# A change to a kernel

A Trainium2 kernel in raw Bass. Each change is traced through the code before it is run; then its result is given, and at the end why.

## The inputs

From the reference program:

~~~python
D_MODEL = 1024
BATCH = 1
SEQ = 512
DEPTH = 2
D_RNN = 1024
RNN_BLOCKS = 16
RNN_BLOCK = D_RNN // RNN_BLOCKS
CONV_WIDTH = 4
LRU_C = 8.0
N_HEADS = 16
QK_NOPE = 64
QK_ROPE = 32
V_HEAD = 64
Q_LORA = 384
KV_LORA = 256
ROPE_THETA = 10000.0
Q_BLOCK = 128
D_MIX = N_HEADS * V_HEAD
IN_WIDTH = 2 * D_RNN + Q_LORA + KV_LORA + QK_ROPE + 2 * D_MIX
D_FF = 3 * D_MODEL
FFN_CONV_WIDTH = 3
ALPHA = (2 * DEPTH) ** 0.25
BETA = (8 * DEPTH) ** -0.25
EPS = 1e-6
NEG_INF = -1e30
HY_WIDTH = D_MODEL // 4
HY_GROUPS = 4
ATT_WIDTH = D_MODEL // 2
ATT_HEADS = 4
ATT_HEAD_DIM = ATT_WIDTH // (2 * ATT_HEADS)
POOL_WINDOWS = (2, 4, 8, 16)
POOL_WIDTH = D_MODEL - HY_WIDTH - ATT_WIDTH
POOL_GROUP = POOL_WIDTH // len(POOL_WINDOWS)
IN_WIDTH_2 = 3 * HY_WIDTH + 3 * ATT_WIDTH + POOL_WIDTH
ROPE_THETA_2 = 500000.0
ROPE_DIM = ATT_HEAD_DIM // 4
HY_EMB = 33
HY_BANDS = (HY_EMB - 1) // 2
HY_FILTER_HIDDEN = 64
HY_DECAY_TARGET = 1e-2
HY_FAST_DECAY = 0.3
HY_SLOW_DECAY = 1.5
HY_SHIFT = 0.0
def setup_inputs(seed=0):
    out = dict(first_inputs(seed))
    for name, value in second_inputs(seed + 1).items():
        if name != "x":
            out[name + "_2"] = value
    return out
def setup_inputs(seed=0):
    import zlib
    import numpy as np
    out = dict(_drawn_inputs(seed))
    spreads = {}
    factors = {'gx_b': 8.0,
     'ga_b': 27.099,
     'q_norm_g': 8.0,
     'kv_norm_g': 8.0,
     'ffn_conv_b': 3.672,
     'hy_conv_b_2': 3.948,
     'hy_fb1_2': 6.194,
     'hy_freq1_2': 5.392,
     'hy_fb2_2': 4.656,
     'hy_freq2_2': 5.101,
     'att_lq1_2': 7.924,
     'att_lk1_2': 5.522,
     'att_lk2_2': 11.13,
     'att_subln_g_2': 3.466,
     'pool_b_2': 7.706,
     'pool_scale_2': 4.454,
     'moe_bgc_2': 7.952,
     'moe_bgf_2': 25.298,
     'ple_bg_2': 26.165,
     'att_lq2_2': 4.401}
    for name, (base, spread) in spreads.items():
        noise = np.random.default_rng([zlib.crc32(name.encode()), seed]).standard_normal(out[name].shape)
        drawn = base * np.exp(spread * noise) if base else spread * noise
        out[name] = jnp.asarray(drawn.astype(out[name].dtype))
    for name, factor in factors.items():
        out[name] = (out[name] * factor).astype(out[name].dtype)
    return out
~~~

## The kernel

This version passes the check below. Parts that the changes do not touch are left out, as marked.

~~~python
from contextlib import ExitStack
import numpy as np
import concourse.bass as bass
from concourse import mybir
F32 = mybir.dt.float32
F32R = mybir.dt.float32r
I32 = mybir.dt.int32
ALU = mybir.AluOpType
ACT = mybir.ActivationFunctionType
AXX = mybir.AxisListType.X
ds = bass.ds
P = 128
S = 512
D = 1024
# ... lines 15 to 22 left out
FC = FF // P
# ... lines 24 to 27 left out
SPLIT = 2
# ... lines 29 to 39 left out
DOWN_PER = FC // 8
# ... lines 41 to 59 left out
    at, out = 0, {}
# ... lines 61 to 67 left out
CST, NCST = columns([("ident", P), ("mask", P), ("invf", 1), ("sign", 1)])
class Count:
    def __init__(self, sem):
        self.sem, self.n, self.off = sem, 0, 0
# ... lines 72 to 74 left out
    def now(self):
        return self.off + self.n
    def step(self, eng, ins):
        self.inc(ins)
        eng.wait_ge(self.sem, self.now())
# ... lines 80 to 92 left out
    def at(self, name, kb, shape, dt=F32):
        size = int(np.prod(shape[1:])) * 4
        off = self.base + int(kb * 1024)
        assert off + size <= self.end, (name, off + size - self.end)
        return self.nc.alloc_sbuf_tensor_at(name, shape, dt, offset=off)
class Shared:
    def __init__(self, nc, mem, ps):
        self.ps = ps
# ... lines 101 to 103 left out
        self.wh = mem.at("wh", 48, [P, SPLIT, 8, P], F32R)
        self.wl = mem.at("wl", 56, [P, SPLIT, 8, P], F32R)
# ... lines 106 to 110 left out
        self.cst = mem.at("cst", 204.625, [P, NCST])
# ... lines 112 to 114 left out
def split_unit(g, nc, sem, sh, slot, split_slot, n, apart=None):
# ... lines 116 to 139 left out
        g.wait_ge(sem["unit_done"], n + 1)
# ... lines 141 to 160 left out
def three(nc, out, wh, wl, xh, xl, first, last, **kw):
    nc.tensor.matmul(out, wh, xh, start=first, stop=False, **kw)
    nc.tensor.matmul(out, wh, xl, start=False, stop=False, **kw)
    return nc.tensor.matmul(out, wl, xh, start=False, stop=last, **kw)
def unit_products(pe, nc, sem, sh, xh, xl, bank, n, parity, first=True, last=True, ready=None, order=range(8), apart=None):
    pe.wait_ge(sem["w_split"], n + 1)
    wh, wl = apart or (sh.wh[:, parity, :, :], sh.wl[:, parity, :, :])
# ... lines 168 to 170 left out
        mm = three(nc, bank, wh[:, k, :], wl[:, k, :], xh[:, k, :], xl[:, k, :],
                   first and k == order[0], last and k == order[-1])
    mm.then_inc(sem["unit_done"], 1)
def two_units(pe, nc, sem, sh, xh, xl, banks, n, parity, ready, order=tuple(range(C8)), at_first=1):
# ... lines 175 to 182 left out
                mm.then_inc(sem["unit_done"], 1)
def counts(layer, per_layer):
    def at(name, value):
        return value + layer * per_layer[name]
    return at
def shifted_norm(nc, sem, sh, r, z0, x0, t0, ident, ones_c, ones_d, eps, eps_copy, gain, shift, sqb, sqa, za, tk, of_x):
    ps, z, xh, xl = sh.ps, sh.z, sh.xh, sh.xl
# ... lines 190 to 192 left out
    delta, square, var, std, rstd, part = (tk[:, n, :] for n in range(6))
# ... lines 194 to 314 left out
    ps, z = sh.ps, sh.z
    ps_bias, ps_sums, ps_sq, ps_sq7, ps_delta = ps[:, 7, 256:256 + C8], ps[:, 1, 0:4 * C8], ps[:, 3, 0:4], ps[:, 2, 0:4], ps[:, 4, :]
    delta, square, var, std, rstd, part = (tk[:, n, :] for n in range(6))
# ... lines 318 to 381 left out
    ps, z, xh, xl = sh.ps, sh.z, sh.xh, sh.xl
# ... lines 383 to 388 left out
        V = nc.vector
# ... lines 390 to 418 left out
def first_block(nc, mem, sh, d_x, d_pos, d_cst, d_w, d_gw, d_par, d_par2):
    with ExitStack() as ctx:
        ps, xh, xl = sh.ps, sh.xh, sh.xl
        at = mem.at
# ... lines 423 to 449 left out
        tmp = at("tmp", 196, [P, 2, S])
        rope = at("rope", 200, [P, S])
        pars = [at("par_0", 202, [P, NPAR1]), at("par_1", 205.6875, [P, NPAR1])]
        cst, ones_d, eps, par2, tk, apart_next = sh.cst, sh.ones_d, sh.eps, sh.par2, sh.tk, sh.apart
# ... lines 454 to 473 left out
        sem, sem_range = sems(nc, ctx, names)
# ... lines 475 to 478 left out
        def col(layer, name, k=0):
            return one(pars[layer], k + PAR1[name][0])
        SCORE_BANK, SCORE_AT = (0, 0, 1, 2), (0, P, 0, 0)
        PB_AT = (7 * P, 8 * P, 4 * P, 0)
# ... lines 483 to 500 left out
        ident = cst[:, CST["ident"][0]:CST["ident"][0] + P]
# ... lines 502 to 510 left out
        with nc.Block() as block:
# ... lines 512 to 583 left out
            def _(pe):
                pe.sem_inc(sem["unit_done"], SPLIT)
                for layer in range(DEPTH):
# ... lines 587 to 610 left out
                    def values(c):
                        n = U_V + c
                        pe.wait_ge(sem["w_split"], at("w_split", n + 1))
                        for t in range(4):
# ... lines 615 to 619 left out
                            for k in range(KVC):
                                wh, wl = (w[:, n % 2, 4 * k:4 * k + 4, :].rearrange("p a b -> p (a b)") for w in (sh.wh, sh.wl))
                                mm = three(nc, ps[:, v_bank(t), :], lat_h[:, k, tok], lat_l[:, k, tok], wh, wl,
                                           k == 0, k == KVC - 1)
                            mm.then_inc(sem["unit_done" if t == 3 else "v_mm"], 1)
# ... lines 625 to 646 left out
                        mm.then_inc(sem["unit_done" if half else "q_mm"], 1)
# ... lines 648 to 660 left out
                            mm.then_inc(sem["unit_done"], 1)
# ... lines 662 to 685 left out
                    def weigh(p):
                        pe.wait_ge(sem["pt_ready"], at("pt_ready", 6 * p + 6))
                        for j in range(4):
                            for i in range(2):
                                h = 2 * p + i
                                mm = nc.tensor.matmul(ps[64 * i:64 * i + 64, 5, j * P:S], vals[:, j, h * VH:h * VH + VH],
                                                      pt[:, i, PT_KEYS[j]:PT_KEYS[j] + (4 - j) * P], start=(j == 0), stop=(j == 3),
                                                      skip_group_check=True)
# ... lines 694 to 776 left out
                    for m in range(C8):
                        if m >= 4:
                            pe.wait_ge(sem["z_ready"], at("z_ready", C8 + m - 3))
                        for q in range(DOWN_PER):
                            if m == 0:
                                pe.wait_ge(sem["ff_done"], at("ff_done", HEAD + FC * (q + 1) // DOWN_PER))
                            unit(ps[:, m % 4, :], U_DOWN + m * DOWN_PER + q, (m * DOWN_PER + q) % 2,
                                 hid_h[:, q * 8:q * 8 + 8, :], hid_l[:, q * 8:q * 8 + 8, :],
                                 first=q == 0, last=q == DOWN_PER - 1)
# ... lines 786 to 808 left out
                        act.wait_ge(sem["unit_done"], at("unit_done", SPLIT + u + 1))
# ... lines 810 to 834 left out
                        act.wait_ge(sem["unit_done"], at("unit_done", SPLIT + U_X + m + 1))
# ... lines 836 to 852 left out
                                act.wait_ge(sem["unit_done"], at("unit_done", SPLIT + U_V + c + 1))
# ... lines 854 to 861 left out
                        act.wait_ge(sem["unit_done"], at("unit_done", SPLIT + g_unit(m) + 1))
# ... lines 863 to 865 left out
                            act.wait_ge(sem["unit_done"], at("unit_done", SPLIT + qk_unit(h // 2) + 1))
# ... lines 867 to 905 left out
                        act.wait_ge(sem["unit_done"], at("unit_done", SPLIT + gate_unit(p, 0) + 1))
                        nc.scalar.activation(tb[:, :], ps[:, 6, :], ACT.Tanh, scale=0.5).then_inc(sem["gb_sig"], 1)
                        evac_pt(h + 1)
                        act.wait_ge(sem["unit_done"], at("unit_done", SPLIT + gate_unit(p, 1) + 1))
# ... lines 910 to 925 left out
                                act.wait_ge(sem["unit_done"], at("unit_done", SPLIT + f * 2 + (U_UP + half + 1)))
# ... lines 927 to 942 left out
            def _(dve):
# ... lines 944 to 956 left out
                ang, n, r = angles[upper, 0, :], angles[upper, 1, :], angles[upper, 2, :]
# ... lines 958 to 966 left out
                for layer in range(DEPTH):
# ... lines 968 to 1063 left out
                            dve.wait_ge(sem["unit_done"], at("unit_done", SPLIT + qk_unit(h // 2) + 1))
# ... lines 1065 to 1091 left out
                    def normalise_rows(h):
# ... lines 1093 to 1095 left out
                        for b in ORDER:
                            rows = pb[:, h % 2, PB_AT[b]:PB_AT[b] + (b + 1) * P]
# ... lines 1098 to 1143 left out
                    def do(ins):
                        step.step(dve, ins)
# ... lines 1146 to 1150 left out
                            dve.wait_ge(sem["unit_done"], at("unit_done", SPLIT + u0 + (m + 1) * per_tile))
# ... lines 1152 to 1178 left out
HW, AW, PW = D // 4, D // 2, D // 4
AHEADS = 4
HYC, AC, PC = HW // P, AW // P, PW // P
LN_EPS = 1e-5
FH = 64
FEMB = 33
EXPERTS, GROUPS, DE = 16, 4, 256
# ... lines 1186 to 1191 stand in the diff
ROWS_E = EXPERTS * P
# ... lines 1193 to 1199 left out
V_QK = V_POOL + PC
# ... lines 1201 to 1209 stand in the diff
PAR2, NPAR2 = columns([("hw", 9 * HYC), ("hb", 3 * HYC), ("fb1", 1), ("fr1", 1), ("fb2", 1), ("fr2", 1),
                       ("bias", HYC), ("lq1", 1), ("lq2", 1), ("lk1", 1), ("lk2", 1), ("lam0", 1), ("lam1", 1),
                       ("sub_g", 1), ("pool_b", PC), ("pool_s", PC), ("in_g", C8), ("in_b", C8), ("ln1_g", C8),
                       ("ln1_b", C8), ("ple_b", C8), ("rbias", 20), ("fw1", FH), ("fw2", FH), ("fw3", 2 * HW),
                       ("poolw", PC * P), ("router", C8 * 20)])
CST2, NCST2 = columns([("ident", P), ("out_g", C8), ("out_b", C8)])
RT, NRT = columns([("tri", P), ("iota", P), ("base", EXPERTS), ("over", EXPERTS), ("tile", TILES), ("tok", 8),
                   ("spare", TILES - EXPERTS), ("first", 4)])
TAB, NTAB = columns([("z", S), ("win", 4 * HW), ("trig", 2 * S), ("icnt", PC * S)])
# ... lines 1219 to 1222 left out
PER2 = {"w_split": U2, "unit_done": U2, "z_ready": C8, "x_ready": 2 * C8, "xa_ready": 2 * C8, "par_in2": 16, "tab_in": 32,
# ... lines 1224 to 1231 stand in the diff
        "picks": 1, "rank_mm": 1, "slot_mm": 1, "slots": 1, "spare_ready": 1, "idx_ready": 1, "half_ready2": 1, "xrow_mm": 8,
# ... lines 1233 to 1240 left out
def second_block(nc, mem, sh, sems_before, d_cst, d_tab, d_w, first_unit, d_par, d_p, d_pw, d_rt, d_eu, d_ed, xrows, ypicks, out):
    with ExitStack() as ctx:
        ps, z, xh, xl = sh.ps, sh.z, sh.xh, sh.xl
        at_ = mem.at
# ... lines 1245 to 1249 left out
        win = at_("win", 76, [P, 4, HW])
        hy = at_("hy", 80, [P, 3 * HYC, S])
# ... lines 1252 to 1257 left out
        icnt = at_("icnt", 132, [P, PC, S])
        emb = at_("emb", 136, [P, S])
# ... lines 1260 to 1268 stand in the diff
        spec = at_("spec", 172, [P, 8, S])
# ... lines 1270 to 1310 left out
        fold = at_("fold", 165, [P, 20])
# ... lines 1312 to 1314 left out
        hid = at_("hid", 192, [P, 2, S])
        tmp = at_("tmp2", 196, [P, 2, S])
        cst = at_("cst2", 204.625, [P, NCST2])
# ... lines 1318 to 1320 left out
        lamt = at_("lamt", 207, [P, 8])
# ... lines 1322 to 1325 left out
        za = at_("za2", 154, [P, S])
# ... lines 1327 to 1333 stand in the diff
                 "rt_in", "xrow_mm", "xrow_evac", "xrow_out", "xg_in0", "xg_in1", "xgt_mm", "xgt_lo", "xgt_hi",
# ... lines 1335 to 1337 left out
        sem, sem_range = sems(nc, ctx, names)
        def chunk(t, k):
            return t[:, k, :] if isinstance(k, int) else t[:, ds(k, 1), :]
        def col(name, k=0, n=1, rows=P):
            at_ = PAR2[name][0] + k
            return par[0:rows, at_:at_ + n]
        def con(name, k=0, n=None):
            at_, w = CST2[name]
            return cst[:, at_ + k:at_ + k + (w if n is None else n)]
        ident = con("ident")
        def turn_bank(j):
# ... lines 1349 to 1359 stand in the diff
        LAST_FIRST = (6, 7, 0, 1, 2, 3, 4, 5)
        entry = entry_norm(nc, sem, sh, sh.cst[:, 0:P], par, PAR2["in_g"][0], PAR2["in_b"][0], tk1)
        norms = [shifted_norm(nc, sem, sh, layer, (1 + layer) * C8, (1 + 2 * layer) * C8, layer * C8, ident, ones_c[:, :], ones_d[:, :],
                              eps[:, 0:1], eps[:, 2:3], lambda k: col("ln1_g", k), lambda k: col("ln1_b", k),
                              sqb, sqa[:, :], za[:, :], tk1, False) for layer in range(DEPTH)]
        nc.all_engine_barrier(sems_to_clear=range(min(sem_range.start, sems_before.start), max(sem_range.stop, sems_before.stop)))
        with nc.Block() as block:
            @block.sync
            def _(sp):
                for layer in range(DEPTH):
# ... lines 1370 to 1375 left out
                    sp.dma_start(icnt[:, :, :], d_tab[:, a:a + w].rearrange("p (a n) -> p a n", a=PC)).then_inc(sem["tab_in"], 16)
                    def load_up(j):
                        b, row = j % EW_BUFS, layer * ROWS_E + j * P
                        sp.dma_start(ew[:, b, 0:EW_UP], d_eu[row:row + P, :]).then_inc(sem[f"ew_up{b}"], 16)
                    def load_down(j):
                        b, row = j % EW_BUFS, layer * ROWS_E + j * P
# ... lines 1382 to 1389 left out
                    sp.wait_ge(sem["s_mm2"], at("s_mm2", 4 * AHEADS))
                    load_ple(early_p[:, :, :], early_w[:, :, :].rearrange("p a b -> p (a b)"), 0)
                    stream_units(sp, sem, sh.ring, d_w, first_unit, layer * U2 + V_OUT + 2, layer * U2 + V_PLEG)
                    sp.wait_ge(sem["unit_done"], at("unit_done", SPLIT + V_PLEG))
# ... lines 1394 to 1418 left out
                    for c in range(4):
                        for q in range(2):
                            row = (4 * q + c) * P
                            sp.dma_start(yg[:, 2 * c + q, :], ypicks[row:row + P, :]).then_inc(sem[f"yg_in{c}"], 16)
# ... lines 1423 to 1428 left out
            def _(g):
# ... lines 1430 to 1434 left out
                for layer in range(DEPTH):
                    at = counts(layer, PER2)
# ... lines 1437 to 1459 stand in the diff
                    split_apart(g, nc, sem, sh, u0 + V_OUT + SPLIT, apart_out)
                    split = u0 + V_OUT + 1 + SPLIT
                    for m in range(C8 - 1):
                        upto = u0 + V_OUT + m + 1 + SPLIT
# ... lines 1464 to 1526 left out
            def _(pe):
                pe.sem_inc(sem["unit_done"], SPLIT)
                for layer in range(DEPTH):
                    at = counts(layer, PER2)
                    T = nc.tensor
                    def unit(bank, n, parity, rh=xh, rl=xl, **kw):
                        unit_products(pe, nc, sem, sh, rh, rl, bank, at("w_split", n), parity, **kw)
                    def flat(w, n, half):
                        return w[:, n % 2, half * 4:half * 4 + 4, :].rearrange("p a b -> p (a b)")
                    if layer == 0:
                        entry[0](pe)
                    two_units(pe, nc, sem, sh, xh, xl, (ps[:, 6, :], ps[:, 7, :]), at("w_split", V_POOL), 0, at("x_ready", 0),
                              **({"order": LAST_FIRST, "at_first": 2} if layer else {}))
# ... lines 1540 to 1546 stand in the diff
                            pe.wait_ge(sem["cos_done"], at("cos_done", n - 3))
                        unit(ps[:, n % 4, :], V_QK + n, n % 2, apart=apart if n == 0 else None)
                        if n == 0:
                            pe.wait_ge(sem["par_in2"], at("par_in2", 16))
                            pe.wait_ge(sem["tab_in"], at("tab_in", 32))
                            pe.wait_ge(sem["pool_in"], at("pool_in", PC))
                            T.matmul(ps[0:FH, 6, :], col("fw1", 0, FH, FEMB), emb[0:FEMB, :],
                                     start=True, stop=True).then_inc(sem["f_mm"], 1)
                            pe.wait_ge(sem["lam_prod"], at("lam_prod", 1))
                            pe.wait_ge(sem["consts"], 2)
                            pe.wait_ge(sem["cst_in2"], 16)
                            T.matmul(ps[:, 7, 0:2], ones[:, :], lamt[:, 0:2], start=True, stop=True).then_inc(sem["lam_mm"], 1)
                        if n == 3:
                            pe.wait_ge(sem["sine"], at("sine", 1))
                            pe.wait_ge(sem["lam_exp"], at("lam_exp", 1))
# ... lines 1562 to 1568 left out
                    for q in range(AC):
# ... lines 1570 to 1579 left out
                        mm.then_inc(sem["unit_done"], 1)
                    def hyena_unit(j):
# ... lines 1582 to 1587 left out
                        if j >= HY_EARLY:
                            pe.wait_ge(sem["spec_evac"], at("spec_evac", 2 * NF - 5 + j))
                        unit(ps[:, 6 + j % 2, :], hy_unit(j), hy_unit(j) % 2)
                    def values_out():
# ... lines 1592 to 1626 stand in the diff
                        if n >= 2:
                            pe.wait_ge(sem["p_ready2"], at("p_ready2", 2 * (n - 1)))
# ... lines 1629 to 1636 left out
                        mm.then_inc(sem["s_mm2"], 1)
                    def turn(n):
# ... lines 1639 to 1641 left out
                        else:
                            pe.wait_ge(sem["pool_done"], at("pool_done", PC))
# ... lines 1644 to 1675 left out
                        pe.wait_ge(sem["pool_y"], at("pool_y", n + 1))
                        T.matmul(ps[:, 4 + n, :], col("poolw", n * P, P), pacc[:, n, 0:S], start=True, stop=True
                                 ).then_inc(sem["poolm_mm"], 1)
# ... lines 1679 to 1706 left out
                                mm.then_inc(sem["unit_done"], 1)
# ... lines 1708 to 1711 left out
                    pe.wait_ge(sem["hy_done"], at("hy_done", 1))
                    out_pair((0,))
                    turn_out(AHEADS - 1)
                    pe.wait_ge(sem["hy_done"], at("hy_done", 2))
# ... lines 1716 to 1798 left out
                    def expert_up(j):
# ... lines 1800 to 1802 left out
                        for u in range(UP_PARTS):
# ... lines 1804 to 1807 left out
                            for i in range(2):
                                k, part = 2 * u + i, slice(i * S, i * S + S)
# ... lines 1810 to 1859 left out
            def _(act):
                for layer in range(DEPTH):
# ... lines 1862 to 1872 left out
                        act.wait_ge(sem["unit_done"], at("unit_done", SPLIT + hy_unit(j) + 1))
# ... lines 1874 to 1880 left out
                        act.wait_ge(sem["unit_done"], at("unit_done", SPLIT + V_POOL + n + 1))
                        A(pool[:, n, PADW:PADW + S], ps[:, 6 + n, :], ACT.Copy).then_inc(sem["pool_in"], 1)
                    for n in range(2 * AC):
                        act.wait_ge(sem["unit_done"], at("unit_done", SPLIT + V_QK + n + 1))
                        A(qk[:, n, :], ps[:, n % 4, :], ACT.Copy, scale=0.125 if n < AC else 1.0).then_inc(sem["proj_evac2"], 1)
                        if n == 1:
                            act.wait_ge(sem["lam_mm"], at("lam_mm", 1))
                            A(lamt[:, 2:4], ps[:, 7, 0:2], ACT.Exp).then_inc(sem["lam_exp"], 1)
# ... lines 1889 to 1892 left out
                    def stack_high(h):
# ... lines 1894 to 1897 left out
                        if h == 3:
                            act.wait_ge(sem["st_lo"], at("st_lo", 3))
                            act.wait_ge(sem["s_mm2"], at("s_mm2", 4))
# ... lines 1901 to 1905 left out
                        A(kb[64:P, :], qk[64:P, AC + h, :], ACT.Copy).then_inc(sem["st_hi"], 1)
# ... lines 1907 to 1909 left out
                    act.wait_ge(sem["unit_done"], at("unit_done", SPLIT + V_V + AC))
                    for t in range(4):
# ... lines 1912 to 1923 stand in the diff
                          ).then_inc(sem["vt_hi"], 1)
# ... lines 1925 to 1932 left out
                    def evac_at(n):
# ... lines 1934 to 1936 left out
                        A(att[:, n % 2, :], ps[:, 4, :], ACT.Copy).then_inc(sem["at_ready"], 1)
                    def head_out(n):
# ... lines 1939 to 1943 left out
                        A(osb[:, h % 2, b, :], ps[:, 5, 0:P], ACT.Copy, scale=r).then_inc(sem["o_sc"], 1)
# ... lines 1945 to 1950 left out
                        if n == 3:
                            act.wait_ge(sem["norm_raw"], at("norm_raw", 1))
                            A(lamt[:, 6:8], lamt[:, 6:8], ACT.Sqrt, bias=eps[:, 1:2]).then_inc(sem["norm_std"], 1)
                    hy_tile(0)
                    act.wait_ge(sem["norm_mm"], at("norm_mm", 1))
                    A(lamt[:, 6:8], ps[:, 7, 0:2], ACT.Copy).then_inc(sem["norm_raw"], 1)
# ... lines 1957 to 1959 left out
                    for n in range(4 * AHEADS):
                        evac_at(n)
                        if n + 2 < 4 * AHEADS:
# ... lines 1963 to 1965 left out
                        if n == VT_AT:
# ... lines 1967 to 1978 stand in the diff
                    for m in range(C8):
# ... lines 1980 to 1982 left out
                        if m == 2:
                            act.wait_ge(sem["p_in"], at("p_in", 32))
                            A(early_ph[:, :, :], early_p[:, :, :], ACT.Copy, scale=0.5).then_inc(sem["pt_hi"], 1)
                            A(early_wh[:, :, :], early_w[:, :, :], ACT.Copy).then_inc(sem["pt_hi"], 1)
                    def ple_evac(m):
                        act.wait_ge(sem["pq_mm"], at("pq_mm", m + 1))
                        A(spec[:, m, :], ps[:, PLE_BANK[m], :], ACT.Copy).then_inc(sem["pq_evac"], 1)
# ... lines 1990 to 1995 left out
                    A(pT_h[:, :, :], pT[:, :, :], ACT.Copy, scale=0.5).then_inc(sem["pt_hi"], 1)
                    A(late_wh[:, :, :], late_w[:, :, :], ACT.Copy).then_inc(sem["pt_hi"], 1)
# ... lines 1998 to 2006 left out
                        act.wait_ge(sem["unit_done"], at("unit_done", SPLIT + V_PLEG + m + 1))
# ... lines 2008 to 2069 left out
                    for i, k in enumerate(LAST_FIRST):
                        if i % 4 == 0:
                            act.wait_ge(sem["xt_mm"], at("xt_mm", 7 + i // 4))
                        if layer + 1 < DEPTH:
                            g_, b_ = col("in_g", k), col("in_b", k)
                            A(xh[:, k, :], ps[:, k, :], ACT.Identity, scale=g_, bias=b_)
                        else:
                            g_, b_ = con("out_g", k, 1), con("out_b", k, 1)
# ... lines 2078 to 2080 left out
            def _(dve):
                step = Count(sem["dve_step2"])
                dve.sem_inc(sem["z_ready"], C8)
                for layer in range(DEPTH):
                    at = counts(layer, PER2)
                    V = nc.vector
                    def do(ins):
                        step.step(dve, ins)
# ... lines 2089 to 2116 left out
                    def pooling(n):
# ... lines 2118 to 2120 left out
                        for half in range(2):
# ... lines 2122 to 2127 left out
                            rows = slice(64 * half, 64 * half + 64)
                            do(V.tensor_tensor(pacc[rows, n, 0:S], cur[rows, lo:lo + S], icnt[rows, n, :], ALU.mult))
                        V.tensor_tensor(pacc[:, n, 0:S], pacc[:, n, 0:S], src[:, PADW:PADW + S], ALU.subtract
                                        ).then_inc(sem["pool_y"], 1)
# ... lines 2132 to 2159 left out
                            dve.wait_ge(sem["lam_exp"], at("lam_exp", 1))
# ... lines 2161 to 2172 left out
                            dve.wait_ge(sem["s_mm2"], at("s_mm2", 4))
# ... lines 2174 to 2184 left out
                    for w, op in ((0, ALU.add), (2, ALU.subtract)):
                        cols = slice(w * HW, w * HW + HW)
# ... lines 2187 to 2189 left out
                    def values_low(c):
                        dve.wait_ge(sem["vt_hi"], at("vt_hi", c + 1))
                        cols = slice(HW + c * P, HW + c * P + P)
                        V.tensor_tensor(rhs3_l[:, :, cols], ps[:, 6 + c, :].rearrange("p (t e) -> p t e", e=P), rhs3_h[:, :, cols],
                                        ALU.subtract).then_inc(sem["vt_ready"], 1)
                    def pool_out(n):
                        dve.wait_ge(sem["poolm_mm"], at("poolm_mm", n + 1))
                        do(V.tensor_scalar(tmp[:, n, :], ps[:, 4 + n, :], col("pool_b", n), col("pool_s", n), ALU.add, ALU.mult))
                        split(tmp[:, n, :], mix_h[:, HYC + AC + n, :], mix_l[:, HYC + AC + n, :], "pool_done")
                    def row_max(n):
                        dve.wait_ge(sem["s_mm2"], at("s_mm2", n + 1))
                        V.reduce_max(small[:, n % 2, 2:4], ps[:, 2 * (n % 2):2 * (n % 2) + 2, :], AXX, negate=True
                                     ).then_inc(sem["nmax2"], 1)
                    def difference(n):
                        dve.wait_ge(sem["p_ready2"], at("p_ready2", 2 * n + 2))
                        sm, r = small[:, n % 2, :], recips(n)
                        do(V.reciprocal(r, sm[:, 4:6]))
# ... lines 2207 to 2212 stand in the diff
                        V.tensor_tensor(osb[:, h % 2, :, :], osb[:, h % 2, :, :],
                                        headv[:, h % 2, 4:8].unsqueeze(2).to_broadcast([P, 4, P]), ALU.mult
                                        ).then_inc(sem["o_nrm"], 1)
                    def att_out(h):
                        dve.wait_ge(sem["ot_mm"], at("ot_mm", h + 1))
                        V.tensor_scalar(tmp[:, h % 2, :], ps[:, 4, :], lamt[:, 5:6], None, ALU.mult).then_inc(sem["ot_taken"], 1)
                        dve.wait_ge(sem["ot_taken"], at("ot_taken", h + 1))
                        split(tmp[:, h % 2, :], mix_h[:, HYC + h, :], mix_l[:, HYC + h, :], "att_done")
                    def hyena_out():
                        dve.wait_ge(sem["att_done"], at("att_done", AHEADS - 1))
# ... lines 2223 to 2229 stand in the diff
                    stack_low(2)
# ... lines 2231 to 2233 left out
                    for n in range(PC):
# ... lines 2235 to 2238 left out
                    for n in range(4 * AHEADS):
# ... lines 2240 to 2251 left out
                        if n == VT_AT:
                            values_low(0)
                            values_low(1)
                        if n == 5:
                            dve.wait_ge(sem["norm_std"], at("norm_std", 1))
# ... lines 2257 to 2263 stand in the diff
                    do(V.memset(router[:, :, 20:32], 0.0))
                    do(V.tensor_tensor(fold[:, :], ident[:, 0:20], ident[:, 32:52], ALU.add))
                    for g in (64, 96):
                        do(V.tensor_tensor(fold[:, :], fold[:, :], ident[:, g:g + 20], ALU.add))
                    V.tensor_copy(router[:, :, 0:20], col("router", 0, C8 * 20).rearrange("p (k n) -> p k n", n=20)
                                  ).then_inc(sem["router_ready"], 1)
                    norm = norms[layer][1]
                    for m in range(C8):
                        if m == 4:
# ... lines 2273 to 2276 left out
                            V.tensor_tensor(early_wl[:, :, :], early_w[:, :, :], early_wh[:, :, :], ALU.subtract).then_inc(sem["pt_lo"], 1)
                        norm.before(dve, do, m)
                        dve.wait_ge(sem["unit_done"], at("unit_done", SPLIT + V_OUT + m + 1))
                        norm.add(dve, do, m, ps[:, (m + 2) % 4, :])
                    norm.normalise(dve, do)
                    V.tensor_scalar(half_b[:, :], col("ple_b", 0, C8), 0.5, None, ALU.mult).then_inc(sem["half_ready2"], 1)
# ... lines 2283 to 2302 left out
                        do(V.tensor_tensor(oh, oh, con_rt("first").unsqueeze(1).to_broadcast([P, 4, 4]), ALU.mult))
# ... lines 2304 to 2381 left out
                    for q in range(2):
                        part = slice(4 * q, 4 * q + 4)
# ... lines 2384 to 2487 left out
        ps = ctx.enter_context(nc.psum_tensor("ps", [P, 8, S], F32))
        mem = Memory(nc)
        sh = Shared(nc, mem, ps)
# ... lines 2491 to 2506 left out
def _first_layout(a):
    out = {}
    w1, gw, par = [], [], []
    for l in range(DEPTH):
# ... lines 2511 to 2539 left out
        up = _units(a["w_up"][l]).reshape(2, FC, P, 1024).transpose(1, 0, 2, 3).reshape(2 * FC, P, 1024)
        w1 += [up, _units(a["w_down"][l])]
        par.append(np.concatenate([_cols(a[n][l]) for n in (
            "conv_w", "conv_b", "gx_b", "ga_b", "lru_lambda", "q_norm_g", "kv_norm_g", "ln1_g", "ln1_b", "ln2_g",
            "ln2_b", "ffn_conv_w", "ffn_conv_b")], 1))
# ... lines 2545 to 2549 left out
    cst = np.zeros((P, NCST), np.float32)
    cst[:, :P] = np.eye(P)
    cst[:, P:2 * P] = np.where(np.arange(P)[None, :] > np.arange(P)[:, None], -1e30, 0.0)
    half = ROPE // 2
# ... lines 2554 to 2557 left out
def _rows(v, rows=P):
    v = np.asarray(v, np.float32)
    v = v.reshape(v.shape[0], -1)
    return np.concatenate([v, np.zeros((P - v.shape[0], v.shape[1]), np.float32)], 0)
def _wide_units(w):
# ... lines 2563 to 2574 stand in the diff
    cos, sin = np.ones((P, S)), np.zeros((P, S))
    inv = (500000.0 ** (-np.arange(0, rd, 2) / rd)).astype(np.float32)
    a = (t.astype(np.float32)[None, :] * inv[:, None]).astype(np.float64)
    for c in (0, 64):
        for i in range(rd // 2):
            for r, sign in ((c + i, -1.0), (c + i + rd // 2, 1.0)):
                cos[r], sin[r] = np.cos(a[i]), sign * np.sin(a[i])
    cst["trig"] = np.concatenate([cos, sin], 1)
    tt = np.linspace(0.0, 1.0, S, dtype=np.float32)
    wp = (np.float32(2 * np.pi) * t.astype(np.float32) / np.float32(S)).astype(np.float32)
    bands = np.linspace(1e-4, (FEMB - 1) // 2 - 1, (FEMB - 1) // 2, dtype=np.float32)
    za = (wp[:, None] * bands[None, :]).astype(np.float64)
# ... lines 2587 to 2593 stand in the diff
        icnt[64 * (g % 2):64 * (g % 2) + 64, g // 2] = 1.0 / (hi - lo + 1)
    cst["icnt"] = icnt.reshape(P, PC * S)
    return dft, idft, cst
def _second_layout(a):
    out = {}
    dft, idft, cst = _tables()
# ... lines 2600 to 2603 left out
    for l in range(DEPTH):
# ... lines 2605 to 2614 left out
        up = np.concatenate([a["moe_w1_2"][l], a["moe_w3_2"][l]], -1).reshape(EXPERTS, C8, P, 2 * DE).transpose(0, 2, 1, 3)
        down = a["moe_w2_2"][l].reshape(EXPERTS, EC, P, D).transpose(0, 2, 1, 3)
# ... lines 2617 to 2643 left out
        par.append(np.concatenate([parts[n] for n in PAR2], 1))
# ... lines 2645 to 2656 left out
def _layout(inputs):
    a = {k: np.asarray(v) for k, v in inputs.items()}
    first, second = _first_layout(a), _second_layout(a)
# ... lines 2660 to 2674 left out
~~~

## The check

Each version is built for the chip and then run in the instruction-level simulator with its race detector on. The run must end, and the outputs must be finite and agree with the reference within bounds. A version can fail by a data race, a semaphore race, a deadlock, NaN or inf, wrong values, a read of memory that it has not written, or a refusal by the build. The simulator fills memory that was never written with NaN and refuses most reads of bytes that still belong to an earlier tile.

## Change 1, to the kernel above

~~~diff
--- before.py
+++ after.py
@@ -1186,6 +1186,7 @@
 EC = DE // P
 PLE = 256
 NF = S // P
+NG = NF // 2
 TILES = EXPERTS + 7
 EW_UP, EW_DOWN = C8 * 2 * DE, EC * D
 EW_BUFS = 3
@@ -1201,9 +1202,9 @@
 V_V = V_QK + 2 * AC
 V_HYA = V_V + AC
 V_DFT = V_HYA + HY_EARLY
-V_HYB = V_DFT + NF
+V_HYB = V_DFT + NG
 V_IDFT = V_HYB + 3 * HYC - HY_EARLY
-V_OUT = V_IDFT + NF
+V_OUT = V_IDFT + NG
 V_PLEG = V_OUT + C8
 U2 = V_PLEG + C8
 PLE_EARLY = 4
@@ -1224,8 +1225,8 @@
         "trig_in": 32, "p_in": 64, "pq_mm": C8, "pq_evac": PLE_EARLY, "rt_in": 16, "proj_evac2": 2 * AC, "cos_done": 2 * AC, "ot_taken": AHEADS, "hy_tap": 3 * HYC, "hy_ready": 3 * HYC, "hy_v": HYC,
         "f_mm": 2, "angle": 2, "sine": 2, "filt_mm": 4, "kf_win": 4, "kf_done": 2, "sqk": 1,
         "norm_mm": 1, "norm_raw": 1, "norm_std": 1, "qk_ready": 2 * AC, "st_hi": AHEADS, "st_lo": AHEADS, "v_ready2": 4, "pool_in": PC, "pool_zero": 1,
-        "pool_y": PC, "poolm_mm": PC, "pool_done": PC, "vt_mm": HYC, "vt_hi": HYC, "vt_ready": HYC, "dft_mm": NF,
-        "spec_evac": 2 * NF, "ys_ready": 2, "hy_done": HYC, "lam_prod": 1, "lam_mm": 1, "lam_exp": 1, "s_mm2": 4 * AHEADS,
+        "pool_y": PC, "poolm_mm": PC, "pool_done": PC, "vt_mm": HYC, "vt_hi": HYC, "vt_ready": HYC, "dft_mm": 3 * NG, "even_out": NF,
+        "spec_evac": 2 * NF, "ys_ready": NG, "hy_done": HYC, "lam_prod": 1, "lam_mm": 1, "lam_exp": 1, "s_mm2": 4 * AHEADS,
         "nmax2": 4 * AHEADS, "p_ready2": 8 * AHEADS, "a_ready2": 4 * AHEADS, "t_mm2": 4 * AHEADS, "at_ready": 4 * AHEADS,
         "o_mm2": 4 * AHEADS, "o_sc": 4 * AHEADS, "o_sq": 4 * AHEADS, "o_std": AHEADS, "o_nrm": AHEADS, "ot_mm": AHEADS,
         "att_done": AHEADS, "router_ready": 1, "logit_mm": 1, "logits": 1, "route_mm": 1, "r_max": 2, "r_exp": 2,
@@ -1260,9 +1261,9 @@
         rhs3_h = at_("rhs3_h", 148, [P, 4, 3 * HW], F32R)
         rhs3_l = at_("rhs3_l", 160, [P, 4, 3 * HW], F32R)
         ys_h = at_("ys_h", 148, [P, 2 * NF, HW], F32R)
-        ytmp = at_("ytmp", 156, [P, NF, HW])
+        folded = at_("folded", 156, [P, NF, HW])
         ys_l = at_("ys_l", 160, [P, 2 * NF, HW], F32R)
-        yfull = at_("yfull", 168, [P, NF, HW])
+        yfull = [at_("yfull0", 188, [P, 2, 2, HW]), at_("yfull1", 168, [P, 2, 2, HW])]
         pool = at_("pool", 172, [P, PC, S + 2 * PADW])
         pacc = at_("pacc", 176.25, [P, PC, S + 2 * PADW])
         pw = at_("pw", 180.5, [P, 2, S + 2 * PADW])
@@ -1327,7 +1328,7 @@
         names = (STREAM_SEMS + LN_SEMS + SHIFT_SEMS + ["par_in2", "cst_in2", "tab_in", "trig_in", "p_in", "proj_evac2", "cos_done", "ot_taken", "hy_tap",
                  "hy_ready", "hy_v", "f_mm", "angle", "sine", "filt_mm", "kf_win", "kf_done",
                  "sqk", "norm_mm", "norm_raw", "norm_std", "qk_ready", "st_hi", "st_lo", "v_ready2", "pool_in", "pool_zero", "pool_step", "pool_y",
-                 "poolm_mm", "pool_done", "vt_mm", "vt_hi", "vt_ready", "dft_mm", "spec_evac", "ys_ready",
+                 "poolm_mm", "pool_done", "vt_mm", "vt_hi", "vt_ready", "dft_mm", "even_out", "spec_evac", "ys_ready",
                  "hy_done", "lam_prod", "lam_mm", "lam_exp", "s_mm2", "nmax2", "p_ready2", "a_ready2",
                  "t_mm2", "at_ready", "o_mm2", "o_sc", "o_sq", "o_std", "o_nrm", "ot_mm", "att_done", "dve_step2",
                  "router_ready", "logit_mm", "logits", "route_mm", "r_max", "r_exp", "picks", "rank_mm", "slot_mm", "slots", "spare_ready", "idx_ready", "half_ready2",
@@ -1349,11 +1350,14 @@
             return 0 if j else 4
         def hy_unit(j):
             return V_HYA + j if j < HY_EARLY else V_HYB + j - HY_EARLY
+        def tokens(t):
+            first = t // 2 + 2 * P * (t % 2)
+            return slice(first, first + 2 * P - 1, 2)
         def recips(n):
             at_ = 8 + n % 4 * 2
             return headv[:, n // 4 % 2, at_:at_ + 2]
         HY_AT = {0: 2, 1: 3, 7: 4, 8: 5}
-        DFT_AT, VT_AT, IDFT_AT = (3, 4, 5, 6), 2, (12, 13, 13, 14)
+        DFT_AT, VT_AT, IDFT_AT = (3, 4, 5, 6), 2, (12, 13)
         ROWS_AT, RANK_AT, LIST_AT = {2: (1, 2), 3: (3, 4), 4: (5, 6), 5: (7,)}, 3, 6
         NEXT_AT = (10, 12)
         PLE_BANK, PLE_FILL = (3, 2, 7, 3), {0: (0,), 1: (1,), 2: range(2, 2 * PLE_EARLY)}
@@ -1437,23 +1441,36 @@
                     nc.gpsimd.memset(pool[:, :, :], 0.0).then_inc(sem["pool_zero"], 1)
                     if layer == 0:
                         entry[3](g)
-                    def spectra_product():
+                    def spectra_product(q):
                         G = nc.gpsimd
-                        g.wait_ge(sem["spec_evac"], at("spec_evac", 2 * NF))
-                        kr, vr = spec[:, 0:NF, 0:HW], spec[:, 0:NF, HW:2 * HW]
-                        vs, ks = spec[:, NF:2 * NF, 0:HW], spec[:, NF:2 * NF, HW:2 * HW]
-                        y = yfull[:, :, :]
+                        g.wait_ge(sem["spec_evac"], at("spec_evac", NF * (q + 1)))
+                        kr, vr = spec[:, NF * q:NF * q + 2, 0:HW], spec[:, NF * q:NF * q + 2, HW:2 * HW]
+                        vs, ks = spec[:, NF * q + 2:NF * q + 4, 0:HW], spec[:, NF * q + 2:NF * q + 4, HW:2 * HW]
+                        part_product = hid[:, 1, :].rearrange("p (a b) -> p a b", b=HW)
                         for part, (a, b, op) in enumerate(((kr, ks, ALU.subtract), (ks, kr, ALU.add))):
-                            rows = slice(part * NF, part * NF + NF)
+                            y = yfull[q][:, part, :, :]
                             step.step(g, G.tensor_tensor(y, vr, a, ALU.mult))
-                            step.step(g, G.tensor_tensor(ytmp[:, :, :], vs, b, ALU.mult))
-                            step.step(g, G.tensor_tensor(y, y, ytmp[:, :, :], op))
-                            step.step(g, G.tensor_scalar(ys_h[:, rows, :], y, 1.0, 0.0, ALU.mult, ALU.add))
-                            G.tensor_tensor(ys_l[:, rows, :], y, ys_h[:, rows, :], ALU.subtract).then_inc(sem["ys_ready"], 1)
-                            g.wait_ge(sem["ys_ready"], at("ys_ready", part + 1))
+                            step.step(g, G.tensor_tensor(part_product, vs, b, ALU.mult))
+                            step.step(g, G.tensor_tensor(y, y, part_product, op))
+                    def fold(q):
+                        G = nc.gpsimd
+                        for part in range(2):
+                            up, down = yfull[q][:, part, 0, :], yfull[q][:, part, 1, :]
+                            for parity in range(2):
+                                G.tensor_tensor(folded[:, 2 * part + parity, :], up, down, ALU.subtract if part != parity else ALU.add
+                                                ).then_inc(step.sem, 1)
+                                step.n += 1
+                        g.wait_ge(step.sem, step.now())
+                        rows = slice(q, 2 * NF, 2)
+                        step.step(g, G.tensor_scalar(ys_h[:, rows, :], folded[:, :, :], 1.0, 0.0, ALU.mult, ALU.add))
+                        G.tensor_tensor(ys_l[:, rows, :], folded[:, :, :], ys_h[:, rows, :], ALU.subtract).then_inc(sem["ys_ready"], 1)
+                        g.wait_ge(sem["ys_ready"], at("ys_ready", q + 1))
                     u0 = layer * U2
                     split_units(g, nc, sem, sh, u0 + SPLIT + 1, u0 + V_IDFT)
-                    spectra_product()
+                    for q in range(NG):
+                        spectra_product(q)
+                    for q in range(NG):
+                        fold(q)
                     split = u0 + V_IDFT
                     norm = norms[layer][3]
                     split_units(g, nc, sem, sh, split, u0 + V_OUT + SPLIT)
@@ -1540,7 +1557,7 @@
                     def filters(t):
                         if t >= 2:
                             pe.wait_ge(sem["kf_win"], at("kf_win", t - 1))
-                        T.matmul(ps[:, 6 + t % 2, :], hid[0:FH, 1, t * P:t * P + P], col("fw3", 0, 2 * HW, FH),
+                        T.matmul(ps[:, 6 + t % 2, :], hid[0:FH, 1, tokens(t)], col("fw3", 0, 2 * HW, FH),
                                  start=True, stop=True).then_inc(sem["filt_mm"], 1)
                     for n in range(2 * AC):
                         if n >= 4:
@@ -1592,35 +1609,37 @@
                         pe.wait_ge(sem["hy_v"], at("hy_v", HYC))
                         for c in range(HYC):
                             for t in range(4):
-                                mm = T.transpose(ps[:, 6 + c, t * P:t * P + P], hy[:, 4 + c, t * P:t * P + P], ident)
+                                mm = T.transpose(ps[:, 6 + c, t * P:t * P + P], hy[:, 4 + c, tokens(t)], ident)
                             mm.then_inc(sem["vt_mm"], 1)
                     def spectra(n):
-                        u = V_DFT + n // 2
+                        q, part, parity = n // 4, n // 2 % 2, n % 2
+                        u = V_DFT + q
                         if n == 0:
                             pe.wait_ge(sem["kf_done"], at("kf_done", 2))
                             pe.wait_ge(sem["vt_ready"], at("vt_ready", HYC))
-                        if n % 2 == 0:
+                        if n % 4 == 0:
                             pe.wait_ge(sem["w_split"], at("w_split", u + 1))
                         if n >= 2:
-                            pe.wait_ge(sem["spec_evac"], at("spec_evac", n - 1))
-                        cols = slice(0, 2 * HW) if n < NF else slice(HW, 3 * HW)
-                        for t in range(4):
-                            b_ = (n % 2) * 4 + t
-                            mm = three(nc, ps[:, 6 + n % 2, :], sh.wh[:, u % 2, b_, :], sh.wl[:, u % 2, b_, :],
-                                       rhs3_h[:, t, cols], rhs3_l[:, t, cols], t == 0, t == 3)
-                        mm.then_inc(sem["dft_mm" if n % 2 == 0 else "unit_done"], 1)
+                            pe.wait_ge(sem["spec_evac"], at("spec_evac", n // 2 * 2))
+                        cols = slice(HW, 3 * HW) if part else slice(0, 2 * HW)
+                        for half in range(2):
+                            b_, t = 4 * part + 2 * parity + half, 2 * parity + half
+                            mm = three(nc, ps[:, 6 + parity, :], sh.wh[:, u % 2, b_, :], sh.wl[:, u % 2, b_, :],
+                                       rhs3_h[:, t, cols], rhs3_l[:, t, cols], half == 0, half == 1)
+                        mm.then_inc(sem["unit_done" if n % 4 == 3 else "dft_mm"], 1)
                     def inverse(q):
                         n = V_IDFT + q
                         if q == 0:
-                            pe.wait_ge(sem["ys_ready"], at("ys_ready", 2))
+                            pe.wait_ge(sem["ys_ready"], at("ys_ready", NG))
                             pe.wait_ge(sem["hy_ready"], at("hy_ready", 3 * HYC))
                         pe.wait_ge(sem["w_split"], at("w_split", n + 1))
-                        for kk in range(2):
-                            f = 2 * q + kk
+                        for i in range(NF):
+                            row = i // 2 * NF + 2 * q + i % 2
+                            wh, wl = (w[:, n % 2, 2 * i:2 * i + 2, :].rearrange("p a b -> p (a b)") for w in (sh.wh, sh.wl))
                             for c in range(HYC):
                                 ch = slice(c * P, c * P + P)
-                                mm = three(nc, ps[:, 6 + c, :], ys_h[:, f, ch], ys_l[:, f, ch], flat(sh.wh, n, kk),
-                                           flat(sh.wl, n, kk), f == 0, f == 7, skip_group_check=True)
+                                mm = three(nc, ps[:, 6 + c, q * 2 * P:(q + 1) * 2 * P], ys_h[:, row, ch], ys_l[:, row, ch], wh, wl,
+                                           i == 0, i == NF - 1, skip_group_check=True)
                         mm.then_inc(sem["unit_done"], 1)
                     def scores(n):
                         h, b = n // 4, n % 4
@@ -1912,12 +1931,9 @@
                         A(v4[:, t, :], ps[:, t, :], ACT.Copy).then_inc(sem["v_ready2"], 1)
                     act.wait_ge(sem["kf_done"], at("kf_done", 2))
                     A(filt[:, :, :, :], filt[:, :, :, :], ACT.Square).then_inc(sem["sqk"], 1)
-                    def spectra_out(n):
-                        if n % 2:
-                            act.wait_ge(sem["unit_done"], at("unit_done", SPLIT + V_DFT + n // 2 + 1))
-                        else:
-                            act.wait_ge(sem["dft_mm"], at("dft_mm", n // 2 + 1))
-                        A(spec[:, n, :], ps[:, 6 + n % 2, :], ACT.Copy).then_inc(sem["spec_evac"], 1)
+                    def even_out(m):
+                        act.wait_ge(sem["dft_mm"], at("dft_mm", m // 2 * 3 + m % 2 * 2 + 1))
+                        A(spec[:, 2 * m + 1, :], ps[:, 6, :], ACT.Copy).then_inc(sem["even_out"], 1)
                     def values_high(c):
                         act.wait_ge(sem["vt_mm"], at("vt_mm", c + 1))
                         A(rhs3_h[:, :, HW + c * P:HW + c * P + P], ps[:, 6 + c, :].rearrange("p (t e) -> p t e", e=P), ACT.Copy
@@ -1967,12 +1983,10 @@
                             values_high(0)
                             values_high(1)
                         if n in DFT_AT:
-                            spectra_out(2 * (n - DFT_AT[0]))
+                            even_out(n - DFT_AT[0])
                         head_out(n)
                         if n == 2:
                             stack_high(3)
-                        if n in DFT_AT:
-                            spectra_out(2 * (n - DFT_AT[0]) + 1)
                     norm = norms[layer][2]
                     norm.residual(act, 0)
                     norm.root_there(act)
@@ -2207,6 +2221,19 @@
                         do(V.tensor_scalar(sm[:, 8:9], r[:, 1:2], sm[:, 4:5], lamt[:, 4:5], ALU.mult, ALU.mult))
                         V.scalar_tensor_tensor(pexp[:, n % 2, 0, :], pexp[:, n % 2, 1, :], sm[:, 8:9], pexp[:, n % 2, 0, :],
                                                ALU.mult, ALU.add).then_inc(sem["a_ready2"], 1)
+                    def spectra_out(m):
+                        q, part = m // 2, m % 2
+                        if part:
+                            dve.wait_ge(sem["unit_done"], at("unit_done", SPLIT + V_DFT + q + 1))
+                        else:
+                            dve.wait_ge(sem["dft_mm"], at("dft_mm", 3 * q + 2))
+                        dve.wait_ge(sem["even_out"], at("even_out", m + 1))
+                        even, odd = spec[:, 2 * m + 1, :], ps[:, 7, :]
+                        V.tensor_tensor(spec[:, 2 * m, :], even, odd, ALU.add).then_inc(sem["spec_evac"], 1)
+                        dve.wait_ge(sem["spec_evac"], at("spec_evac", 2 * m + 1))
+                        if part:
+                            even, odd = odd, even
+                        V.tensor_tensor(spec[:, 2 * m + 1, :], even, odd, ALU.subtract).then_inc(sem["spec_evac"], 1)
                     def norm_out(h):
                         dve.wait_ge(sem["o_std"], at("o_std", h + 1))
                         do(V.reciprocal(headv[:, h % 2, 4:8], headv[:, h % 2, 4:8]))
@@ -2223,7 +2250,9 @@
                         dve.wait_ge(sem["unit_done"], at("unit_done", SPLIT + V_OUT))
                         for c in range(HYC):
                             do(V.tensor_scalar(tmp[:, c, :], hy[:, 4 + c, :], col("bias", c), None, ALU.mult))
-                            do(V.scalar_tensor_tensor(tmp[:, c, :], ps[:, 6 + c, :], lamt[:, 6 + c:7 + c], tmp[:, c, :], ALU.mult, ALU.add))
+                            natural = tmp[:, c, :].rearrange("p (t o) -> p t o", o=2)
+                            do(V.scalar_tensor_tensor(natural, ps[:, 6 + c, :].rearrange("p (o t) -> p t o", o=2), lamt[:, 6 + c:7 + c], natural,
+                                                      ALU.mult, ALU.add))
                             do(V.tensor_tensor(tmp[:, c, :], tmp[:, c, :], hy[:, c, :], ALU.mult))
                             split(tmp[:, c, :], mix_h[:, c, :], mix_l[:, c, :], "hy_done")
                         dve.wait_ge(sem["hy_done"], at("hy_done", HYC))
@@ -2257,7 +2286,9 @@
                             do(V.reciprocal(lamt[:, 6:8], lamt[:, 6:8]))
                         if n >= 6 and n % 4 == 2:
                             att_out((n - 6) // 4)
-                        if n == IDFT_AT[-1]:
+                        if n in DFT_AT:
+                            spectra_out(n - DFT_AT[0])
+                        if n == IDFT_AT[-1] + 1:
                             hyena_out()
                     norm_out(AHEADS - 1)
                     att_out(AHEADS - 1)
@@ -2563,12 +2594,11 @@
     return w.reshape(-1, 2, P, S).transpose(0, 2, 1, 3).reshape(-1, P, 2 * S)
 def _tables():
     t = np.arange(S)
-    f = np.arange(S) + 0.5
+    f = np.arange(S // 2) + 0.5
     ang = 2 * np.pi * np.outer(t, f) / (2 * S)
-    fwd = np.concatenate([np.cos(ang), np.sin(ang)], 1)
-    b = fwd.reshape(4, P, 2 * NF, P).transpose(2, 1, 0, 3)
-    dft = b.reshape(NF, 2, P, 4 * P).transpose(0, 2, 1, 3).reshape(NF, P, 8 * P)
-    idft = _wide_units(np.concatenate([np.cos(ang).T, np.sin(ang).T], 0) / S)
+    both = np.stack([np.cos(ang), np.sin(ang)]).reshape(2, 2, P, 2, NG, P)
+    dft = both.transpose(4, 2, 0, 3, 1, 5).reshape(NG, P, 8 * P)
+    idft = both.reshape(2, 2 * P, 2, NG, P).transpose(2, 4, 0, 3, 1).reshape(NG, P, 8 * P) / S
     cst = {}
     cst["ident"] = np.eye(P)
     rd = 64 // 4
@@ -2587,7 +2617,7 @@
     cst["z"] = _rows(np.concatenate([tt[:, None], np.cos(za), -np.sin(za)], 1).T)
     deltas = np.linspace(np.log(1e-2) / 1.5, np.log(1e-2) / 0.3, HW)
     win = np.exp(-tt.astype(np.float64)[:, None] * np.abs(deltas)[None, :])
-    cst["win"] = win.reshape(4, P, HW).transpose(1, 0, 2).reshape(P, 4 * HW)
+    cst["win"] = win.reshape(2, P, 2, HW).transpose(2, 0, 1, 3).reshape(4, P, HW).transpose(1, 0, 2).reshape(P, 4 * HW)
     icnt = np.zeros((P, PC, S))
     for g, w in enumerate((2, 4, 8, 16)):
         lo, hi = np.clip(t - w // 2, 0, S - 1), np.clip(t + w // 2 - 1, 0, S - 1)
~~~

### Trace

**Step 1, hunks in order.**
- `NG = NF // 2` gives 2. `V_HYB` and `V_OUT` advance by `NG`, so `U2` loses 4 units.
- `PER2`: `dft_mm` 6, new `even_out` 4, `ys_ready` 2.
- SBUF: `folded` at 156, `yfull` a pair at 188 and 168, `ytmp` gone.
- `names` gains `even_out`; new helper `tokens`; `IDFT_AT` becomes (12, 13).
- Pool engine: `spectra_product(q)` and `fold(q)`, with `hid[:, 1, :]` as scratch.
- PE: `filters` and the `hy` transposes take `tokens(t)`; `spectra` and `inverse` change; banks 6 and 7.
- ACT: `even_out(m)` replaces `spectra_out`. DVE: new `spectra_out(m)`; `hyena_out` reads interleaved tokens and is called at `IDFT_AT[-1] + 1`.
- Host: `dft`, `idft` and `win` are permuted.

**Step 2, token order.** `both.reshape(2, 2, P, 2, NG, P)` splits token = 256a + 2p + b. The transpose `(4, 2, 0, 3, 1, 5)` puts trig, b, a into block 4·trig + 2b + a. PE uses `b_, t = 4 * part + 2 * parity + half, 2 * parity + half`, the same block. `tokens(t)` starts at `t // 2 + 2 * P * (t % 2)`: t=0 gives 0..254, t=1 gives 256..510, t=3 gives 257..511, each 128 elements of step 2. That is parity t//2, half t%2. `win` reshaped to (a, p, b) and transposed to (b, a, p) has tile 2b + a. Filters, values, window and matrix agree, and token 0 stays at tile 0, partition 0.

**Step 3, is the forward identity right?** With θ = 2πt(f+.5)/1024, the partner frequency has angle πt − θ. Its cosine is (−1)^t cos θ and its sine −(−1)^t sin θ. The partner row is therefore even − odd for cosine and odd − even for sine. DVE computes the sum into `spec[:, 2 * m, :]`, then a difference into `2 * m + 1`, with `even, odd = odd, even` when `part`. For q=0 the rows are 0, 1 cosine and 2, 3 sine; for q=1, 4, 5 and 6, 7. `kr`, `vr`, `vs` and `ks` slice exactly these, and columns `HW:3*HW` serve the sine as before.

**Step 4, is the inverse right?** Even t needs cosine up+down and sine up−down; odd t the opposite signs. `ALU.subtract if part != parity else ALU.add` gives add, subtract, subtract, add for (0,0), (0,1), (1,0), (1,1). `rows = slice(q, 2 * NF, 2)` stores entry 2·part+parity at row 4·part + 2·parity + q. `inverse(q)` reads `i // 2 * NF + 2 * q + i % 2`, where q is now the parity and i%2 the frequency block. For q=1: rows 2, 3, 6, 7. `idft`, after `(2, 4, 0, 3, 1)`, is parity, frequency partition, then columns (2·trig + block)·256 + t/2, which `2 * i:2 * i + 2` selects. Each output is 256 columns of bank `6 + c`. `"p (o t) -> p t o"` sends column o·256 + t to token 2t + o, matching `natural`.

**Step 5, does the second `start` spoil the first half?** `inverse(1)` at i=0 clears written-bits across the whole bank. The Trainium skill's PSUM page says bits are cleared, not data, and columns 0..255 have finished accumulating. They keep their values. The two channel groups sit in separate banks. In `spectra`, half 0 starts and half 1 stops one whole 512-column group.

**Step 6, semaphore counts.** `dft_mm` rises for n = 0, 1, 2, 4, 5, 6, six times; `unit_done` for n = 3 and 7. `even_out(m)` waits m//2·3 + m%2·2 + 1: 1, 3, 4, 6, which are n = 0, 2, 4, 6. DVE waits `3 * q + 2`: 2 and 5, which are n = 1 and 5; for odd m it waits for the unit. `spec_evac` gets eight increments, all from DVE. No count disagrees with its `PER2` entry.

**Step 7, can banks 6 and 7 be overwritten early?** `spectra(n)` waits `n // 2 * 2`: n=2 waits 2, n=4 waits 4, n=7 waits 6. The second DVE operation of a pair gives the even count, after `even_out` was awaited, so both banks are drained. The late `hyena_unit` wait is `2 * NF - 5 + j`. If j=4 and 5 are the late ones, as `HY_AT` suggests, they wait 7 and 8: at 7, ACT has read bank 6; at 8, DVE has finished bank 7.

**Step 8, DVE operands.** `V.tensor_tensor(spec[:, 2 * m, :], even, odd, ALU.add)` has one PSUM input and one SBUF input, within the PSUM page's limit. The in-place difference waits first for the sum's `spec_evac` 2m+1, and it reads and writes identical addresses. `scalar_tensor_tensor` in `hyena_out` likewise has one PSUM tensor, with `lamt` as pointer scalar and all starts at partition 0.

**Step 9, SBUF overlaps.** `rhs3_h` is 148..160 KiB and `rhs3_l` 160..172. `folded` (156..160), `yfull[1]` (168..172) and `ys_h`/`ys_l` lie inside them. `yfull[1]` is first written after `spec_evac` 8, hence after every DFT matmul; the folds follow it. `yfull[0]` takes 188..192, just above `spec` (172..188) and below `hid` (192..196). `hid[:, 1, :]` was last read by `filters`, whose chain through `filt_mm`, `kf_win` and `kf_done` precedes `spec_evac`. Other tenants of 188..196 are declared in left-out lines. Any DVE or PE user that precedes the DFT is ordered by `spec_evac`, and `inverse(0)` waits `ys_ready` 2, which follows the last read of `yfull`.

**Step 10, Pool engine order.** Every multiply and combine goes through `step.step`, so the shared scratch is awaited before reuse. `fold` increments four independent operations, then does `g.wait_ge(step.sem, step.now())`, and `fold(1)` begins after `ys_ready` 1. The local `fold` function shadows the SBUF `fold` only inside the Pool function; the printed writer of that tensor is in the DVE function.

**Step 11, is there a cycle?** PE `spectra(2)` needs DVE's `spectra_out(0)`, which needs ACT's `even_out(0)` and PE's `spectra(1)`, all earlier pairs. On DVE, `spectra_out` comes last in a trip, before only `hyena_out`; at n=6 it follows `att_out(0)`, whose PE producer is in left-out lines. Splitting up to `V_IDFT` needs at most unit `V_IDFT − 3`, and `V_IDFT` itself needs `V_IDFT − 2`, both complete without `ys_ready`. `U2` fell by an even count, so split parity holds across layers. `hyena_out` still runs at n=14, after `att_out(2)`, and `SPLIT + V_OUT` counts both inverses. The PE calls of `spectra` and `inverse` are unprinted.

**Step 12, forecast.** No printed line yields a fault. The riskiest new access is `yfull[0]` at 188 with the `hid` scratch; its printed ordering is `g.wait_ge(sem["spec_evac"], at("spec_evac", NF * (q + 1)))` before, and PE's `ys_ready` wait after. The residual risk is an unseen tenant there, or a cycle around `att_out(0)`. The version is expected to pass.

Verdict before the run: it passes the check (chance of passing: 83 in 100).

### Result

The version passed the check. It also gave the right result on a Trainium2 chip.

## Why change 1 passed

A near version deadlocked:

~~~text
DeadlockException: Deadlock detected!
simulate(): machine quiescent with 5 timeline(s) still parked — deadlock:
  Core 0: DVE waits for an instruction of its own.
  The program has branches, so an instruction said to be still to come may never run.
  Core 0: DVE is stuck at I-21009 (EventSemaphore, just before kernel.py:2252): att_done (Sem171) is 2 and must be >= 3. DVE I-21040 (TensorTensor, kernel.py:2105) would add 1, but comes 17 instructions after this wait, on the same engine; 5 more instructions would add to it.
[cut]
~~~

From that version to this one:

~~~diff
--- before.py
+++ after.py
@@ -2289,5 +2289,5 @@
                         if n in DFT_AT:
                             spectra_out(n - DFT_AT[0])
-                        if n == IDFT_AT[-1]:
+                        if n == IDFT_AT[-1] + 1:
                             hyena_out()
                     norm_out(AHEADS - 1)
@@ -2599,5 +2599,5 @@
     both = np.stack([np.cos(ang), np.sin(ang)]).reshape(2, 2, P, 2, NG, P)
     dft = both.transpose(4, 2, 0, 3, 1, 5).reshape(NG, P, 8 * P)
-    idft = both.reshape(2, 2 * P, 2, NG, P).transpose(2, 4, 0, 3, 1).reshape(NG, P, 8 * P) * 2 / S
+    idft = both.reshape(2, 2 * P, 2, NG, P).transpose(2, 4, 0, 3, 1).reshape(NG, P, 8 * P) / S
     cst = {}
     cst["ident"] = np.eye(P)
~~~

The place most easily broken is where DVE calls `hyena_out`. That function opens with `dve.wait_ge(sem["att_done"], at("att_done", AHEADS - 1))`, so layer 0 needs `att_done` at 3. In the head loop, DVE itself raises it through `att_out((n - 6) // 4)` at n = 6, 10 and 14, one increment per call. The change shortens `IDFT_AT` from (12, 13, 13, 14) to (12, 13), so `IDFT_AT[-1]` falls from 14 to 13. The old condition would now fire one trip before `att_out(2)`. The new one, `n == IDFT_AT[-1] + 1`, keeps the call at n = 14, after `att_out(2)` in the same trip.

The near version kept `n == IDFT_AT[-1]`. Its message fits exactly: DVE is stuck with `att_done` 2, needs 3, and the next increment, I-21040, lies 17 instructions later on the same engine. The further 5 are the last head of layer 0 and four of layer 1. The rule comes from code and message: DVE cannot pass a wait whose only increment it issues later.

The near version also had `* 2 / S`. The fold already joins each partner pair, so `/ S` is the right scale; doubling the convolution there was not run to a result.

The trace in hindsight. Step 11 decided it: "`hyena_out` still runs at n=14, after `att_out(2)`". It did not quote the `att_done` wait of `AHEADS - 1` = 3 that makes this order necessary. Step 4 checked the layout of `idft` but not its scale `/ S`.

Recounted: `att_out` at 6, 10, 14; `dft_mm` six increments, waits 1, 3, 4, 6 and 2, 5; late hyena waits 7 and 8.

Steps 9 and 11 rested on left-out lines: other tenants of 188 to 196 KiB, the PE calls of `spectra` and `inverse`, and the producer for `att_out(0)`. The simulator's pass settles those for its run; the correct chip result is separate evidence. No second fault was named.

To carry over. When a change shortens a schedule tuple whose last entry also triggers a call on an in-order engine, recompute that trip and check that every increment the call waits for, if issued by the same engine, comes earlier.
